# A change to a kernel

A Trainium2 kernel in raw Bass. Each change is traced through the code before it is run; then its result is given, and at the end why.

## The inputs

From the reference program:

~~~python
D_MODEL = 1024
BATCH = 1
SEQ = 256
DEPTH = 2
GRID_W = 64
N_Q_HEADS = 8
N_KV_HEADS = 2
HEAD_DIM = 64
Q_BLOCK = 128
ROPE_THETA = 10000.0
ATTN_WIDTH = N_Q_HEADS * HEAD_DIM
KV_WIDTH = N_KV_HEADS * HEAD_DIM
SGU_GROUPS = 8
SGU_WIDTH = 512
SGU_GROUP_DIM = SGU_WIDTH // SGU_GROUPS
SGU_CHUNK = 128
Q_END = ATTN_WIDTH
K_END = Q_END + KV_WIDTH
V_END = K_END + KV_WIDTH
Z_END = V_END + 2 * SGU_WIDTH
GA_END = Z_END + D_MODEL
IN_COLS = GA_END + D_MODEL
N_EXPERTS = 64
TOP_K = 8
N_GROUPS = 8
TOPK_GROUPS = 4
EXPERT_FF = 256
SHARED_FF = 256
ROUTED_SCALE = 2.5
MOE_BLOCK = 128
ALPHA = (2 * DEPTH) ** 0.25
BETA = (8 * DEPTH) ** -0.25
CTX_LEN = 256
N_MIXERS = 2
N_ATT = (DEPTH + 1) // 2
N_RWKV = DEPTH // 2
ATT_Q_HEADS = D_MODEL // HEAD_DIM
ATT_KV_HEADS = ATT_Q_HEADS // 4
ATT_GROUP = ATT_Q_HEADS // ATT_KV_HEADS
WINDOW = 128
BLOCK = 128
ROPE_BASE = 10000.0
RWKV_HEADS = D_MODEL // HEAD_DIM
DECAY_LORA = 64
ICLR_LORA = 64
GATE_LORA = 128
D_FF = 4 * D_MODEL
def setup_inputs(seed=0):
    out = dict(first_inputs(seed))
    for name, value in second_inputs(seed + 1).items():
        if name != "x":
            out[name + "_2"] = value
    return out
def setup_inputs(seed=0):
    import zlib
    import numpy as np
    out = dict(_drawn_inputs(seed))
    spreads = {}
    factors = {'q_scale': 8.0,
     'k_scale': 8.0,
     'sgu_ln_g': 8.0,
     'sgu_ln_b': 8.0,
     'b_spatial': 8.0,
     'w_branch_a': 2.785,
     'att_q_gain_2': 8.0,
     'att_k_gain_2': 8.0,
     'att_sink_2': 8.0,
     'rwkv_w1_2': 5.009,
     'rwkv_w2_2': 4.826,
     'rwkv_gn_g_2': 2.769,
     'rwkv_gn_b_2': 28.036}
    for name, (base, spread) in spreads.items():
        noise = np.random.default_rng([zlib.crc32(name.encode()), seed]).standard_normal(out[name].shape)
        drawn = base * np.exp(spread * noise) if base else spread * noise
        out[name] = jnp.asarray(drawn.astype(out[name].dtype))
    for name, factor in factors.items():
        out[name] = (out[name] * factor).astype(out[name].dtype)
    return out
~~~

## The kernel

This version passes the check below. Parts that the changes do not touch are left out, as marked.

~~~python
import math
from itertools import chain, groupby
from contextlib import ExitStack
import numpy as np
import concourse.bass as bass
from concourse import mybir
from concourse.alu_op_type import AluOpType as ALU
ACT = mybir.ActivationFunctionType
F32 = mybir.dt.float32
F32R = mybir.dt.float32r
AX = mybir.AxisListType.X
ALPHA = 4.0 ** 0.25
# ... lines 13 to 15 left out
NROUND = 7680
NAHEAD = 3
FORMS = {1: (128,), 2: (64, 64), 3: (64, 32, 32)}
PLAN = (2, 2, 3, 3, 3, 1, 2, 2, 3, 1, 3, 3, 3, 3, 1, 3, 2, 3, 3, 3, 3, 1, 3, 3, 2, 3)
FIRST = (16, 17, 18, 19)
NR = len(PLAN)
# ... lines 22 to 36 left out
class Values:
    def __init__(self):
        self.known, self.counting = {}, True
    def __getitem__(self, key):
        return self.known.get(key, (None, 1)) if self.counting else self.known[key]
    def last(self, *keys):
        return max((self[k] for k in keys), key=lambda x: x[1])
class Signal:
    def __init__(self, sem, at):
        self.sem, self.at, self.n = sem, at, 0
    def __call__(self, key=None, by=1):
# ... lines 48 to 53 left out
    def now(self):
        return self.sem, self.n
class Banks:
    def __init__(self, tiles):
        self.tiles, self.of = tiles, {}
        self.restart()
    def restart(self):
        self.freed, self.turn, self.among = [() for _ in self.tiles], 0, range(8)
# ... lines 62 to 65 left out
    def hold(self, i, key, *freed):
        old, self.freed[i], self.of[key] = self.freed[i], freed, self.tiles[i]
        return self.tiles[i], old
class Slots:
    def __init__(self, tiles, places, landed):
        self.places, self.tiles, self.landed, self.of, self.at = places, tiles, landed, {}, {}
# ... lines 72 to 77 left out
        old, self.used[i], self.of[key], self.at[key] = self.used[i], used, self.tiles[i], self.places[i]
# ... lines 79 to 88 left out
class ScalarSteps:
    def __init__(self, e, done):
        self.e, self.done = e, done
    def act(self, out, in_, func, key=None, bias=0.0, scale=1.0, accum=None):
        more = {} if accum is None else {"accum_out": accum}
        self.e.wait_ge(*self.done.now())
        self.e.activation(out, in_, func, bias=bias, scale=scale, **more).then_inc(*self.done(key))
    def cp(self, out, in_, key=None):
        self.act(out, in_, ACT.Copy, key)
    def fma(self, out, in_, scale, bias, key=None):
        self.act(out, in_, ACT.Identity, key, bias=bias, scale=scale)
class VectorSteps:
    def __init__(self, e, done):
        self.e, self.done = e, done
    def tt(self, out, a, b, op, key=None):
        self.e.wait_ge(*self.done.now())
        self.e.tensor_tensor(out, a, b, op).then_inc(*self.done(key))
    def stt(self, out, a, s, b, op0, op1, key=None):
        self.e.wait_ge(*self.done.now())
        self.e.scalar_tensor_tensor(out, a, s, b, op0, op1).then_inc(*self.done(key))
    def ts(self, out, a, s1, s2, op0, op1, key=None):
        more = (s1, None, op0) if op1 is None else (s1, s2, op0, op1)
        self.e.wait_ge(*self.done.now())
        self.e.tensor_scalar(out, a, *more).then_inc(*self.done(key))
    def fma(self, out, in_, scale, bias, key=None):
        self.ts(out, in_, scale, bias, ALU.mult, ALU.add, key)
    def red(self, out, a, op, key=None):
        self.e.wait_ge(*self.done.now())
        self.e.tensor_reduce(out, a, AX, op).then_inc(*self.done(key))
    def rcp(self, out, a, key=None):
        self.e.wait_ge(*self.done.now())
        self.e.reciprocal(out, a).then_inc(*self.done(key))
    def cp(self, out, a, key=None):
        self.e.wait_ge(*self.done.now())
        self.e.tensor_copy(out, a).then_inc(*self.done(key))
    def ms(self, out, value, key=None):
        self.e.wait_ge(*self.done.now())
        self.e.memset(out, value).then_inc(*self.done(key))
    def top8(self, out, a, key=None):
        self.e.wait_ge(*self.done.now())
        self.e.max(out, a).then_inc(*self.done(key))
    def drop8(self, out, vals, a, imm, key=None):
        self.e.wait_ge(*self.done.now())
        self.e.match_replace(out, vals, a, imm).then_inc(*self.done(key))
    def bns(self, out, a, key=None):
        self.e.wait_ge(*self.done.now())
        self.e.bn_stats(out, a).then_inc(*self.done(key))
    def bna(self, out, a, key=None):
        self.e.wait_ge(*self.done.now())
        self.e.bn_aggr(out, a).then_inc(*self.done(key))
    def scan(self, out, a, b, key=None):
# ... lines 140 to 145 left out
def f32(a):
    return a.bitcast(F32)
def group(pe, out, pairs, start=True, stop=True):
    ins = None
    for i, (a, b) in enumerate(pairs):
        ins = pe.matmul(out, a, b, start=start and i == 0, stop=stop and i == len(pairs) - 1)
    return ins
def program(nc, D, out):
    ctx = ExitStack()
    with ctx:
        def sb(name, n):
            return ctx.enter_context(nc.sbuf_tensor(name, [128, n], F32))
        at = Values()
# ... lines 159 to 165 left out
        XS = sb("XS", 2048)
# ... lines 167 to 173 left out
        mod1 = sb("mod1", 2 * 32)
# ... lines 175 to 178 left out
        small = sb("small", 512)
        routing = sb("routing", 832)
        gates = sb("gates", 2 * 1024)
        flags = ctx.enter_context(nc.sbuf_tensor("flags", [128, 320], mybir.dt.int32))
        kept = nc.dram_tensor("kept", (128, 3584), F32, kind="Internal").ap()
        psum = Banks([ctx.enter_context(nc.psum_tensor(f"ps{i}", [128, 512], F32)) for i in range(8)])
# ... lines 185 to 188 left out
        made = signal("pe_made")
        acted = signal("act_did")
        formed = signal("dve_did")
        filled = signal("pool_did")
        out_landed = signal("out_landed")
        tables = {name: signal("s_" + name) for name in
# ... lines 195 to 197 left out
        tiles = [arena[:, o:o + 2048] for o in place]
# ... lines 199 to 210 left out
        def vec(name, n=8):
            o = VO[name]
            return vecs[:, o:o + n]
        def keep_warm(pe, b, n):
            for _ in range(n):
                pe.matmul(b[:, 0:256], ident[:, :], condr[:, 0:256], start=True, stop=True)
# ... lines 217 to 223 left out
        def load(sp, key, used, src, parts=None, also=()):
# ... lines 225 to 230 left out
            dst = tile[:, 0:src.shape[1]] if parts is None else tile.rearrange("p (a b) -> p a b", a=parts)
            sp.dma_start(dst, src).then_inc(*weights.landed[i](key, 16))
        def freed(pe, old):
            for key in old:
                reach(pe, *at[key])
        def reach(pe, sem, n):
            if reached.get(sem, 0) < n:
                pe.wait_ge(sem, n)
                reached[sem] = n
        VECTORS = [(0, v) for v in range(6)] + [(1, v) for v in range(6)]
# ... lines 241 to 248 stand in the diff
            return range(first, first + PIECES_AT[l][i])
        def vector_at(l, i):
            return VECTORS_AT[l].get(i)
# ... lines 252 to 254 left out
        def partial_dve(dve, do, n):
            u, q, a, w = n // 4, n % 4, partial[n // 4 % 2], weights.of["mod piece", n]
            dve.wait_ge(*at["mod piece", n])
            if q == 0 and u - 2 >= FROM[0]:
                dve.wait_ge(*at["mod sums", u - 2])
# ... lines 260 to 265 left out
        def sums_of_partial_pe(pe, u):
# ... lines 267 to 279 left out
            ins.then_inc(*made(("mod sums", u)))
# ... lines 281 to 296 left out
        def turned_sums_pe(pe, u):
# ... lines 298 to 305 left out
            ins.then_inc(*made(("mod turned", u)))
        def mods_dve(dve, do, u):
            l, v = VECTORS[u]
            dve.wait_ge(*at["mod sums", u])
            if v in (2, 5):
                dve.wait_ge(*at["gate bias", l, v])
                for h in range(2):
                    dst = gate[v // 3][:, h * 512:h * 512 + 512]
# ... lines 314 to 463 left out
        def turned_pe(pe, l, which, ready):
            xk = XS[:, :].rearrange("p (t d k) -> p t k d", t=2, k=8)
            for k2 in range(4):
# ... lines 467 to 479 stand in the diff
                        ins = pe.transpose(psum.of["turned", l, which, k2][:, c:c + 128], xk[:, t, 2 * k2 + kk, :], ident[:, :])
# ... lines 481 to 487 stand in the diff
                if k // 2 % 2 != mine:
                    continue
                if k % 2 == 0:
# ... lines 491 to 501 stand in the diff
            do.bna(LN[1][:, i, :], LN[0][:, i, :, :], ("ln stats", key, i))
        def ln_rest(dve, do, key, t, g, bvec, dst, i):
            f = slice(i * 1024, i * 1024 + 1024)
            do.stt(t[:, f], t[:, f], LN[1][:, i, 0:1], g, ALU.subtract, ALU.mult)
# ... lines 506 to 511 stand in the diff
                do.act(LN[2][:, i:i + 1], LN[1][:, i, 1:2], ACT.Sqrt, ("ln root", key, i), bias=eps5[:, 0:1])
        def rope_dve(dve, do, key, src, tmp, nt, nh, gain, cs, sn, swap):
            ss = small[:, 64:64 + nt * nh].rearrange("p (t h) -> p t h", t=nt)
            do.tt(tmp, src, src, ALU.mult)
            do.red(ss, tmp, ALU.add, ("rms sum", key))
            dve.wait_ge(*at["rms root", key])
# ... lines 518 to 529 left out
        def rope_act(act, do, key, nt, nh):
            ss = small[:, 64:64 + nt * nh].rearrange("p (t h) -> p t h", t=nt)
            act.wait_ge(*at["rms sum", key])
# ... lines 533 to 684 left out
        def attend_act(act, H):
            do, name = ScalarSteps(act, acted), H.name
            for i in range(H.n + 2):
                for x in range(2):
                    h = 2 * i + x
                    for t in range(2):
                        if i < H.n:
# ... lines 692 to 696 left out
                            do.act(H.weights_of(h, t), H.scores_of(h, t), ACT.Exp, (name, "p", h, t), bias=H.low[:, n:n + 1],
                                   scale=0.125, accum=H.sums[:, n:n + 1])
                        if t == 0 and x < H.span(i - 1):
                            hh = 2 * i - 1
                            if i > 2:
                                act.wait_ge(*at[name, "values", i - 3, H.span(i - 3) - 1])
# ... lines 703 to 716 left out
        def ended(eng, name, *others):
            for other in others:
                eng.wait_ge(*at["end", name, other])
# ... lines 720 to 742 left out
        M = MixerMemory()
# ... lines 744 to 749 left out
        def mixer_pool(pool, l):
# ... lines 751 to 753 left out
            pool.dma_start(rw, D["router_w"][l]).then_inc(*tables["router"](None, 16))
            pool.dma_start(rb, D["router_b"][l].partition_broadcast(128)).then_inc(*tables["router"](("router", l), 16))
            for dst, src in ((M.gain, D["qk_gain"][l].partition_broadcast(128)), (M.tabs, D["rope1"]),
                             (M.sg, D["sgu_g"][l].partition_broadcast(128)),
                             (M.sbv, D["sgu_b"][l].partition_broadcast(128)),
                             (M.lg, D["ln1_g"][l].partition_broadcast(128)),
                             (M.lb, D["ln1_b"][l].partition_broadcast(128)), (M.ws, D["w_sp"][l])):
                pool.dma_start(dst, src).then_inc(*tables["mixer"](("mixer", l), 16) if dst is M.ws else tables["mixer"](None, 16))
        def gate_bias(pool, l, v):
            if l:
# ... lines 764 to 769 stand in the diff
                for n in range(4 * FROM[0]):
                    if n == XAT:
                        sp.dma_start(XS[:, :].rearrange("p (t n) -> p t n", t=2), D["x"].rearrange("(t p) n -> p t n", p=128)) \
                            .then_inc(*tables["x"]("x", 16))
# ... lines 774 to 787 left out
        def mixer_pe(pe, pump, l):
            reach(pe, *at["ident"])
            if l == 0:
                reach(pe, *at["cond rows"])
                b, old = psum.take("warm", "cond rows")
                freed(pe, old)
# ... lines 794 to 800 stand in the diff
                    keep_warm(pe, b, 2)
                    first_vectors_pe(pe, n)
# ... lines 803 to 818 stand in the diff
                w = weights.of["w_in", l, i].rearrange("p (k c) -> p k c", k=8)
                reach(pe, *at["w_in", l, i])
                for c in range(2):
                    b, old = psum.take(("gates", l, i, c), ("gates out", l, i, c))
                    freed(pe, old)
                    group(pe, b[:, 0:256], [(w[:, k, c * 128:c * 128 + 128], M.hv[:, k, :]) for k in range(8)]) \
                        .then_inc(*made(("gates", l, i, c)))
# ... lines 826 to 854 left out
            for a in range(2):
# ... lines 856 to 861 left out
                ins.then_inc(*made(("obT", l, a)))
# ... lines 863 to 887 left out
            end(("mixer", l), "pe", made)
        def mixer_act(act, l):
            do = ScalarSteps(act, acted)
            if l:
# ... lines 892 to 911 stand in the diff
            act.wait_ge(*at["obT", l, 1])
            do.cp(M.obT[:, 512:1024], psum.of["obT", l, 1][:, 0:512], ("obT out", l, 1))
            ln_act(act, do, ("mixer", l))
            end(("mixer", l), "act", acted)
        def mixer_dve(dve, pump, l):
# ... lines 917 to 924 left out
            def modulations(*steps_):
                for i in steps_:
                    if i and vector_at(l, i - 1) is not None:
                        turned_sums_dve(dve, do, vector_at(l, i - 1))
                    if i < 15:
                        for n in pieces_at(l, i):
                            partial_dve(dve, do, n)
                        if vector_at(l, i) is not None:
                            mods_dve(dve, do, vector_at(l, i))
            for i in range(3):
                modulations(i)
                for t in range(2):
                    dve.wait_ge(*at["pz", l, i, t])
                    do.cp(M.PQv[:, t, i * 256:i * 256 + 256], psum.of["pz", l, i, t][:, 0:256], ("pz out", l, i, t))
            def pairs(v):
                if len(v.shape) == 3:
                    w_ = v.rearrange("p h (j e) -> p h j e", e=2)
# ... lines 942 to 952 stand in the diff
            rz = small[:, 128:130]
            dve.wait_ge(*at["pz out", l, 6, 1])
            for t in range(2):
                do.bns(zs[:, t, 0:6], Zv[:, t, 512:1024])
                do.bna(zm[:, t, :], zs[:, t, 0:6], ("sgu stats", l) if t else None)
            dve.wait_ge(*at["sgu root", l])
# ... lines 959 to 977 left out
            dve.wait_ge(*at["obT", l, 0])
            do.cp(M.obT[:, 0:512], psum.of["obT", l, 0][:, 0:512], ("obT out", l, 0))
            dve.wait_ge(*at["gates out", l, 14, 1])
            for mt in range(8):
                b = psum.of["y", l, mt]
                dve.wait_ge(*at["y", l, mt])
# ... lines 984 to 989 stand in the diff
                    z = Zv[:, t, i * 256:i * 256 + 256]
                    dve.wait_ge(*at["mixed", l, i, t])
# ... lines 992 to 1026 left out
        E = ExpertMemory()
        ACC = 4
        EXTRA = (NEXTRA - 2, NEXTRA - 1)
        class ContextMemory:
            def __init__(self):
# ... lines 1032 to 1039 left out
                norm_rows = arena[:, NROUND + 2048:NROUND + 4096]
# ... lines 1041 to 1155 left out
        def early_act(act, do, l, p, x):
# ... lines 1157 to 1178 left out
            if kind == "keys":
                act.wait_ge(*at["c keys", n])
                do.act(CX.kv[:, 2 * n:2 * n + 2, :], b[:, :].rearrange("p (a t) -> p a t", a=2), ACT.Copy, ("c keys out", n),
                       scale=vec("k_gain", 1))
# ... lines 1183 to 1198 left out
        def early_dve(dve, do, l, p, x):
            kind, n = context_before(l, p, x)
            two = slice(2 * n, 2 * n + 2)
            if kind == "qkv" and n != 5:
                ss = CX.head_sums[n % 2]
                dve.wait_ge(*at["c root", n])
# ... lines 1205 to 1230 left out
            if kind == "values":
                dve.wait_ge(*at["c values", n])
                do.cp(CX.qv[:, n, :], b[:, 0:256], ("c o", n))
        def over(eng, done, l, block):
# ... lines 1235 to 1241 left out
            with eng.Else():
                if n:
                    eng.wait_ge(done.sem, n)
                eng.sem_inc(done.sem, done.n - n)
# ... lines 1246 to 1253 left out
        def rounds(l):
            for p in range(-1, NR):
                Q = (p + 3) // 2 if p % 2 else (p + 2) // 2
                ks = (range(4) if p % 2 else range(4, 8)) if Q < NQ else ()
                yield p, p + 1 if p < NR - 1 else None, Q, ks
        def moe_pool(pool, l):
            ended(pool, ("mixer", l), "pe", "act", "dve")
# ... lines 1261 to 1272 stand in the diff
                pool.dma_start(kept[:, 0:2048], CX.rows).then_inc(*tables["kept"](None, 16))
                pool.dma_start(kept[:, 2048:3072], gates[:, 0:1024]).then_inc(*tables["kept"](None, 16))
                pool.dma_start(kept[:, 3072:3584], rw).then_inc(*tables["kept"]("c kept", 16))
                pool.wait_ge(*at["c kept"])
        def expert_rows(eng, name, l, e, first=FIRST):
# ... lines 1278 to 1282 left out
        def moe_sp(sp, l):
            weights.size, weights.turn, weights.fresh = NRING + EXTRA[l], NRING, ("mixer", l)
            load(sp, ("ws_gate", l), ("shared gate", l), D["ws_gate"][l])
            for p, new, _, _ in rounds(l):
                if new == 2:
                    ended(sp, ("mixer", l), "pe", "act", "dve")
                    if l:
                        sp.wait_ge(*at["c kept"])
                        sp.dma_start(gates[:, 0:1024], kept[:, 2048:3072]).then_inc(*tables["rows"](None, 16))
                        sp.dma_start(CX.rows, kept[:, 0:2048]).then_inc(*tables["rows"]("c queries kept", 16))
                    else:
                        sp.dma_start(CX.rv, D["ctx"].rearrange("(t p) n -> p t n", p=128)).then_inc(*tables["rows"]("rows", 16))
                    sp.wait_ge(*at["ids", l])
                    if l:
                        sp.wait_ge(*at["scores", l])
                        sp.dma_start(rw, kept[:, 3072:3584]).then_inc(*tables["rows"]("c values kept", 16))
# ... lines 1299 to 1309 left out
                if new == SHARE:
                    load(sp, ("ws_up", l), ("shared up", l), D["ws_up"][l])
# ... lines 1312 to 1318 stand in the diff
            freed(pe, old)
            for t in range(2):
                ins = group(pe, b[:, t * 64:t * 64 + 64],
# ... lines 1322 to 1365 left out
            def gather(Q, k, i):
# ... lines 1367 to 1369 left out
                for kk in range(2):
                    ins = group(pe, b[:, kk * 256:kk * 256 + 256],
# ... lines 1372 to 1377 stand in the diff
            gather(0, 6, 1)
            b, old = psum.hold(ACC, ("sorted", l), ("ids", l))
# ... lines 1380 to 1397 left out
            for p, new, Q, ks in rounds(l):
# ... lines 1399 to 1487 left out
                if new == SHARE:
# ... lines 1489 to 1499 left out
                    for t in range(2):
                        for nh in range(2):
                            o = t * 1024 + nh * 512
                            pe.matmul(psum.tiles[ACC + t * 2 + nh][:, :], E.scaled, XS[:, o:o + 512], start=False, stop=False)
# ... lines 1504 to 1525 stand in the diff
        def moe_act(act, l):
            do = ScalarSteps(act, acted)
            ended(act, ("mixer", l), "pe", "dve")
# ... lines 1529 to 1532 left out
            act.wait_ge(*at["ln", ("mixer", l), 1])
# ... lines 1534 to 1542 left out
            def gather(Q, k):
# ... lines 1544 to 1547 left out
            for k in (0, 1, 4, 5):
                gather(0, k)
            if not l:
                context_rows_act(act, do)
# ... lines 1552 to 1558 stand in the diff
                if new is not None:
                    act.wait_ge(*at["up", l, new])
                    do.act(E.HA[:, 0:256], psum.of["gu", l, new][:, 0:256], ACT.Silu, ("ha", l, new))
# ... lines 1562 to 1575 left out
                early_act(act, do, l, p, 1)
                for k in ks[0:2]:
# ... lines 1578 to 1583 stand in the diff
                for w, same in groupby(zip(places_of(r), columns_of(r)), lambda c: c[1][1] - c[1][0]):
                    same = list(same)
# ... lines 1586 to 1592 left out
        def moe_dve(dve, l):
# ... lines 1594 to 1647 left out
            def gather(Q, k):
# ... lines 1649 to 1685 left out
            for p, new, Q, ks in rounds(l):
# ... lines 1687 to 1695 left out
                if p >= 0:
                    for nh in range(2):
                        dve.wait_ge(*at["yd", l, p, nh])
                        if p:
# ... lines 1700 to 1706 stand in the diff
                if new is not None:
                    dve.wait_ge(*at["ha", l, new])
# ... lines 1709 to 1734 left out
                if p >= 0 and p % 2 == 0 and p < NR - 4:
                    choose((p + 4) // 2)
                if p < 0 and l:
# ... lines 1738 to 1759 stand in the diff
            freed(pe, old)
            reach(pe, *at[key, "squared", s])
            group(pe, b[:, 0:256], [(ones[:, :], sq[:, k, :]) for k in range(8)]).then_inc(*made((key, "squares", s)))
        def norm_act(act, do, key, l, which, s, sq, R, AB, dst_of, *waits):
# ... lines 1764 to 1769 left out
        def norm_root(act, do, key, s, R):
            act.wait_ge(*at[key, "squares", s])
            do.act(R, psum.of[key, "squares", s][:, 0:256], ACT.Sqrt, (key, "root", s), bias=eps6[:, 0:1],
                   scale=1.0 / 1024)
# ... lines 1774 to 1781 left out
        def norm_factor(dve, do, key, l, which, s, R, AB):
            ab = AB[:, s * 8:s * 8 + 8]
            do.stt(ab, mv2[:, l, 3 * which + 1, :, s], 1.0, vec(f"n{which + 1}g{l}"), ALU.add, ALU.mult)
            dve.wait_ge(*at[key, "root", s])
# ... lines 1786 to 1791 left out
        def eighths_act(act, do, key, l, which, streams, m, added):
            for k in range(8):
                act.wait_ge(*at[*added, k])
# ... lines 1795 to 2164 left out
        class AttentionMemory:
# ... lines 2166 to 2188 left out
            def values(self, h, c):
                o = h // 4 * 64
                return self.PQv[:, c, 1280 + o:1344 + o] if c < 2 else CX.v[:, c - 2, o:o + 64]
        B = AttentionMemory()
# ... lines 2193 to 2198 left out
        def attention_pool(pool):
            ended(pool, ("moe", 1), "pe", "act", "dve")
            pool.dma_start(B.both_k_context, kept[:, 2048:3072].rearrange("p (a t) -> p a t", a=4)) \
                .then_inc(*tables["attention"](None, 16))
            pool.dma_start(B.gain, D["gain2"].partition_broadcast(128)).then_inc(*tables["attention"](None, 16))
            pool.dma_start(B.tabs, D["rope2"]).then_inc(*tables["attention"](None, 16))
            pool.dma_start(B.mask, D["mask"]).then_inc(*tables["attention"]("attention", 16))
# ... lines 2206 to 2224 left out
        def turning_pe(pe, s, src):
            sv = src.rearrange("p (t n) -> p t n", t=2)
            for k2 in range(4):
# ... lines 2228 to 2234 left out
                ins.then_inc(*made(("columns", s, k2)))
        def attention_pe(pe, pump):
# ... lines 2237 to 2244 left out
            reach(pe, *at["ctx"])
            turning_pe(pe, 1, weights.of["ctx"])
# ... lines 2247 to 2253 stand in the diff
            b, old = psum.take(("qkv", "squares", 0), ("qkv", "root", 0))
            freed(pe, old)
# ... lines 2256 to 2301 left out
            eighths_pe(pe, ("mlp", 0), [0], MLP[0])
            hidden_pe(pe, 0, 0, [(3,)])
# ... lines 2304 to 2309 stand in the diff
            act.wait_ge(*at["c values", 7])
            for k2 in range(4):
                act.wait_ge(*at["columns", 1, k2])
# ... lines 2313 to 2320 stand in the diff
            norm_root(act, do, "qkv", 0, B.R)
            for k in range(1, 8, 2):
# ... lines 2323 to 2340 left out
        def turned_heads(eng, do, a):
            eng.wait_ge(*at["qkT 2", a])
            dst = B.qv[:, a:a + 2, :] if a < 8 else B.kv[:, a - 8:a - 6, 0:256]
            do.cp(dst, psum.of["qkT 2", a][:, :].rearrange("p (a t) -> p a t", a=2), ("qkT 2 out", a))
        def attention_dve(dve, pump):
# ... lines 2346 to 2348 left out
            def context_added(mt):
                x = X[1][:, mt, :]
                dve.wait_ge(*at["columns out", 1, mt // 2])
                dve.wait_ge(*at["attended", mt, 1])
# ... lines 2353 to 2360 stand in the diff
                context_added(mt)
            eighths_dve(dve, do, "qkv", 0, 0, [0], B)
# ... lines 2363 to 2375 left out
            for i, t in BLOCKS:
# ... lines 2377 to 2387 left out
                dve.wait_ge(*at["head root", i, t])
# ... lines 2389 to 2406 left out
        class ScanMemory:
# ... lines 2408 to 2441 left out
            def values(self, q):
# ... lines 2443 to 2581 left out
        def spread_pe(pe, key, rows, ready, warm=0):
# ... lines 2583 to 2593 left out
        def spread_dve(dve, do, key, dst, done=None):
# ... lines 2595 to 2669 left out
        def mix(do, s, m, dst, ks=range(8)):
# ... lines 2671 to 2766 left out
        def scan_pe(pe, s, d):
# ... lines 2768 to 2827 left out
            for j, c, z, after in steps(s, d):
# ... lines 2829 to 2863 left out
                for lev in range(1, 5):
# ... lines 2865 to 2893 left out
                    else:
# ... lines 2895 to 2900 left out
                        values, = alternate(by_values(t))
# ... lines 2902 to 2905 left out
                last, = alternate(by_state(t))
# ... lines 2907 to 2911 left out
                last, = alternate(heads(b, m.Xt, m.T, cross=True))
# ... lines 2913 to 2917 left out
                last, = alternate(heads(b, m.GL[1], m.U1, cross=True))
                last.then_inc(*made(key("w")))
                yield
                if s == 0:
                    y = two_banks("y")
                    last, = alternate(read(y, m.GK, False))
# ... lines 2924 to 2926 left out
                last, = alternate(heads(b, m.Xt, m.T, cross=True))
                last.then_inc(*made(key("u")))
                if s == 0:
                    reach(pe, *at[key("y values")])
                    last, = alternate(read_state(y))
# ... lines 2932 to 2935 left out
                if carried:
# ... lines 2937 to 2939 left out
                    last, = alternate(to_state(dz))
                    last.then_inc(*made(key("dz")))
                if s == 0:
                    reach(pe, *at[key("y state")])
                    last, = alternate(read(y, m.GB, True))
                    last.then_inc(*made(key("y")))
                yield
        def scan_act(act, s, d):
# ... lines 2948 to 2960 left out
            for j, c, _, after in steps(s, d):
# ... lines 2962 to 2972 left out
                for lev in range(1, 5):
                    if (s, d, j) == (0, 0, 2):
                        act.wait_ge(*at["rk", lev])
                        for k in (2 * lev - 2, 2 * lev - 1):
                            do.act(R.bonus[:, k, :], R.bonus[:, k, :], ACT.Copy, ("bonus part", lev) if k % 2 else None,
                                   scale=vec("r_k")[:, k:k + 1])
# ... lines 2979 to 3266 left out
        def root_act(act, do, r):
            act.wait_ge(*at["var sums", r])
            do.act(R.var[r], banked(r, psum.of["var sums", r], 1)[:, 0, :], ACT.Sqrt, ("var root", r), bias=epsg[:, 0:1],
                   scale=1.0 / 64)
# ... lines 3271 to 3388 left out
        class HalfNorm:
            m = MLP[1]
            def dst(self, part, k):
# ... lines 3392 to 3571 left out
        def pool(gp):
            gp.memset(ident[:, :], 0.0).then_inc(*filled("zeros"))
            gp.wait_ge(*at["zeros"])
            gp.affine_select(out=ident[:, :], in_=ident[:, :], compare_op=ALU.not_equal, fill=1.0, base=0,
                             pattern=[[-1, 128]], channel_multiplier=1).then_inc(*filled("ident"))
            gp.dma_start(ltri, D["ltri"].partition_broadcast(128)).then_inc(*tables["ltri"]("ltri", 16))
            gp.dma_start(tri, D["tri"]).then_inc(*tables["tri"]("tri", 16))
            gp.wait_ge(*at["mod piece", 4 * FROM[0] - 1])
            mixer_pool(gp, 0)
            gate_bias(gp, 0, 2)
            gate_bias(gp, 0, 5)
            moe_pool(gp, 0)
# ... lines 3584 to 3589 stand in the diff
            rwkv_pool(gp)
            mlp_pool(gp, 1, ("read out added", 0, 1))
            rows_pool(gp)
# ... lines 3593 to 3596 left out
        at.counting = False
# ... lines 3598 to 3613 left out
def vi(v):
    return np.asarray(v).reshape(128, -1)
def vs(v):
    return np.ascontiguousarray(np.asarray(v).reshape(-1, 128).T)
def both(a, f):
    return np.stack([f(a[l]) for l in range(a.shape[0])])
def layout(I):
    I = {k: np.asarray(v) for k, v in I.items()}
# ... lines 3622 to 3625 left out
    def put(name, a):
        nonlocal n
        a = np.asarray(a, dtype=a.dtype)
        cols.append(a)
        off[name] = n
        n += a.shape[1]
    for l in range(2):
# ... lines 3633 to 3638 stand in the diff
        put(f"n1g{l}", vs(I["norm1_g_2"][l]))
        put(f"n2g{l}", vs(I["norm2_g_2"][l]))
# ... lines 3641 to 3650 left out
    put("q_gain", np.tile(np.asarray(I["att_q_gain_2"][0]), 2)[:, None])
    put("k_gain", np.tile(np.asarray(I["att_k_gain_2"][0]), 2)[:, None])
# ... lines 3653 to 3757 left out
    D, given = {}, {}
    for name, a in arrays.items():
        D[name] = nc.dram_tensor("in_" + name, a.shape, F32, kind="ExternalInput").ap()
# ... lines 3761 to 3766 left out
~~~

## The check

Each version is built for the chip and then run in the instruction-level simulator with its race detector on. The run must end, and the outputs must be finite and agree with the reference within bounds. A version can fail by a data race, a semaphore race, a deadlock, NaN or inf, wrong values, a read of memory that it has not written, or a refusal by the build. The simulator fills memory that was never written with NaN and refuses most reads of bytes that still belong to an earlier tile.

## Change 1, to the kernel above

~~~diff
--- before.py
+++ after.py
@@ -241,8 +241,8 @@
         FROM = (2, 8, 12)
         XAT = 5
         partial = [arena[:, ARENA - (NAHEAD + 1) * 2048 + i * 1024:ARENA - (NAHEAD + 1) * 2048 + i * 1024 + 1024] for i in range(2)]
-        PIECES_AT = ((1, 1, 1, 2, 2, 2, 2, 2, 2, 2, 2, 2, 2, 1, 0), (2, 2, 2, 2, 2, 2, 2, 2, 0, 0, 0, 0, 0, 0, 0))
-        VECTORS_AT = ({4: 2, 6: 3, 8: 4, 10: 5, 12: 6, 14: 7}, {3: 8, 5: 9, 7: 10, 9: 11})
+        PIECES_AT = ((1, 1, 2, 2, 1, 1, 2, 2, 2, 2, 2, 2, 2, 2, 0), (2, 2, 2, 2, 1, 1, 2, 2, 2, 0, 0, 0, 0, 0, 0))
+        VECTORS_AT = ({4: 2, 6: 3, 8: 4, 10: 5, 12: 6, 14: 7}, {3: 8, 5: 9, 8: 10, 10: 11})
         assert all(sum(PIECES_AT[l]) == 4 * len(VECTORS_AT[l]) == 4 * (FROM[l + 1] - FROM[l]) for l in range(2))
         def pieces_at(l, i):
             first = 4 * FROM[l] + sum(PIECES_AT[l][:i])
@@ -467,13 +467,14 @@
                 _, old = psum.take(("turned", l, which, k2), ("turned out", l, which, 2 * k2 + 1))
                 freed(pe, old)
             if l or which:
-                keep_warm(pe, psum.of["turned", l, which, 0], 7 if which else 14)
+                keep_warm(pe, psum.of["turned", l, which, 0], 7 if which else 8)
                 spare, old = psum.take(("turned warm", l, which))
                 freed(pe, old)
             for t in range(2):
-                if t and (l or which):
-                    keep_warm(pe, spare, 2 if which else 5)
-                reach(pe, *at[ready(t)])
+                if t and which:
+                    keep_warm(pe, spare, 2)
+                for key in ready(t):
+                    reach(pe, *at[key])
                 for k2 in range(4):
                     for kk in range(2):
                         c = kk * 256 + t * 128
@@ -481,7 +482,7 @@
                     if t:
                         ins.then_inc(*made(("turned", l, which, k2)))
             if l or which:
-                keep_warm(pe, spare, 6)
+                keep_warm(pe, spare, 6 if which else 1)
         def turned_out(eng, do, mine, dst, l, which):
             o = l * 32 + which * 16
             for k in range(8):
@@ -491,11 +492,16 @@
                     eng.wait_ge(*at["turned", l, which, k // 2])
                 do.fma(dst[:, k * 256:k * 256 + 256], psum.of["turned", l, which, k // 2][:, k % 2 * 256:k % 2 * 256 + 256],
                        mod1[:, o + 8 + k:o + 9 + k], mod1[:, o + k:o + k + 1], ("turned out", l, which, k))
+        def first_product(pe, l, out, pairs_of):
+            for n, k in enumerate((0, 2, 1, 3, 4, 6, 5, 7)):
+                reach(pe, *at["turned out", l, 0, k])
+                ins = pe.matmul(out, *pairs_of(k), start=n == 0, stop=n == 7)
+            return ins
         def turned_done(eng, l, which):
             eng.wait_ge(*at["turned out", l, which, 5])
             eng.wait_ge(*at["turned out", l, which, 7])
         LN = [small[:, 16:40].rearrange("p (t s c) -> p t s c", t=2, s=2), small[:, 48:52].rearrange("p (t c) -> p t c", t=2),
-              small[:, 52:54]]
+              small[:, 52:54], small[:, 54:56]]
         def ln_half(do, t, i, h):
             do.bns(LN[0][:, i, h, :], t[:, i * 1024 + h * 512:i * 1024 + h * 512 + 512])
         def ln_stats(do, key, i):
@@ -506,6 +512,24 @@
             dve.wait_ge(*at["ln root", key, i])
             do.rcp(LN[2][:, i:i + 1], LN[2][:, i:i + 1])
             do.stt(dst[:, f], t[:, f], LN[2][:, i:i + 1], bvec, ALU.mult, ALU.add, ("ln", key, i))
+        def ln_factors(dve, do, key, i):
+            rstd, shift = (LN[n][:, i:i + 1] for n in (2, 3))
+            dve.wait_ge(*at["ln root", key, i])
+            do.rcp(rstd, rstd)
+            do.ts(shift, LN[1][:, i, 0:1], rstd, -1.0, ALU.mult, ALU.mult, ("ln factors", key, i))
+        def normed_half(do, l, t, h):
+            dst = XS[:, t * 1024 + h * 512:t * 1024 + h * 512 + 512]
+            do.fma(dst, psum.tiles[ACC + t * 2 + h][:, :], LN[2][:, t:t + 1], LN[3][:, t:t + 1], ("ln", ("moe", l), t, h))
+            if at.counting:
+                at.known["sum out", l, t * 2 + h] = do.done.now()
+        def folded(do):
+            shift, scale, both_ = mod1[:, 32:40], mod1[:, 40:48], small[:, 132:140]
+            do.tt(both_, vec("ln2b0"), scale, ALU.mult)
+            do.tt(shift, shift, both_, ALU.add)
+            do.tt(scale, scale, vec("ln2g0"), ALU.mult)
+            if at.counting:
+                for v in range(2):
+                    at.known["mod", 0, 1, v, 3] = formed.now()
         def ln_act(act, do, key):
             for i in range(2):
                 act.wait_ge(*at["ln stats", key, i])
@@ -764,6 +788,11 @@
                 ended(pool, ("mixer" if v == 2 else "moe", 0), "dve")
             pool.dma_start(gate[v // 3], D["b_gate"][l][(v // 3) * 1024:(v // 3) * 1024 + 1024].partition_broadcast(128)) \
                 .then_inc(*tables[f"gate_bias_{v}"](("gate bias", l, v), 16))
+        def norm_rows(pool):
+            pool.wait_ge(*at["obT", 1, 1])
+            for i, name in enumerate(("ln2_g", "ln2_b")):
+                pool.dma_start(M.PP[:, i * 1024:i * 1024 + 1024], D[name][0].partition_broadcast(128)) \
+                    .then_inc(*tables["moe"]("ln2 rows" if i else None, 16))
         def mixer_sp(sp, pump, l):
             weights.size = NRING + NAHEAD
             if l == 0:
@@ -794,7 +823,7 @@
                 for n in range(XAT):
                     first_vectors_pe(pe, n)
                     keep_warm(pe, b, 2)
-            turned_pe(pe, l, 0, lambda t: ("ln", ("moe", l - 1), t) if l else "x")
+            turned_pe(pe, l, 0, lambda t: [("ln", ("moe", l - 1), t, h) for h in range(2)] if l else ["x"])
             if l == 0:
                 turned_sums_pe(pe, 0)
                 for n in range(XAT, 4 * FROM[0]):
@@ -803,16 +832,18 @@
                 turned_sums_pe(pe, 1)
                 b, old = psum.take("warm behind")
                 freed(pe, old)
-                keep_warm(pe, b, 3)
-            turned_done(pe, l, 0)
+                keep_warm(pe, b, 1)
             for i in range(7):
                 w = weights.of["w_in", l, i].rearrange("p (k c) -> p k c", k=8)
                 reach(pe, *at["w_in", l, i])
                 for t in range(2):
                     b, old = psum.take(("pz", l, i, t), ("pz out", l, i, t))
                     freed(pe, old)
-                    group(pe, b[:, 0:256], [(M.hv[:, k, t * 128:t * 128 + 128], w[:, k, :]) for k in range(8)]) \
-                        .then_inc(*made(("pz", l, i, t)))
+                    if i or t:
+                        ins = group(pe, b[:, 0:256], [(M.hv[:, k, t * 128:t * 128 + 128], w[:, k, :]) for k in range(8)])
+                    else:
+                        ins = first_product(pe, l, b[:, 0:256], lambda k: (M.hv[:, k, 0:128], w[:, k, :]))
+                    ins.then_inc(*made(("pz", l, i, t)))
                     if vector_at(l, i) is not None:
                         (turned_sums_pe if t else sums_of_partial_pe)(pe, vector_at(l, i))
             for i in range(7, 15):
@@ -892,20 +923,26 @@
                 ended(act, ("moe", l - 1), "pe", "dve")
             act.wait_ge(*mods(0, l, 0, 1))
             turned_out(act, do, 1, M.hT, l, 0)
-            for i in range(3, 7):
-                for t in range(2):
-                    act.wait_ge(*at["pz", l, i, t])
-                    do.act(M.Zv[:, t, (i - 3) * 256:(i - 3) * 256 + 256], psum.of["pz", l, i, t][:, 0:256], ACT.Gelu,
-                           ("pz out", l, i, t))
+            def value_gates(*steps_):
+                for i in steps_:
+                    for t in range(2):
+                        act.wait_ge(*at["pz", l, i, t])
+                        do.act(M.Zv[:, t, (i - 3) * 256:(i - 3) * 256 + 256], psum.of["pz", l, i, t][:, 0:256], ACT.Gelu,
+                               ("pz out", l, i, t))
+            def branch_gates(*steps_):
+                for i in steps_:
+                    for c in range(2):
+                        act.wait_ge(*at["gates", l, i, c])
+                        do.act(M.GSv[:, 2 * (i - 7) + c, :], psum.of["gates", l, i, c][:, 0:256], ACT.Sigmoid,
+                               ("gates out", l, i, c))
+            value_gates(3, 4)
             rope_act(act, do, ("mixer", l), 2, 10)
+            value_gates(5, 6)
+            branch_gates(7, 8)
             zm = small[:, 124:128].rearrange("p (t c) -> p t c", t=2)
             act.wait_ge(*at["sgu stats", l])
             do.act(small[:, 128:130], zm[:, :, 1], ACT.Sqrt, ("sgu root", l), bias=eps5[:, 0:1])
-            for i in range(7, 15):
-                for c in range(2):
-                    act.wait_ge(*at["gates", l, i, c])
-                    do.act(M.GSv[:, 2 * (i - 7) + c, :], psum.of["gates", l, i, c][:, 0:256], ACT.Sigmoid,
-                           ("gates out", l, i, c))
+            branch_gates(*range(9, 15))
             act.wait_ge(*at["qkT", l, 1])
             do.cp(M.qT[:, 512:1024], psum.of["qkT", l, 1][:, 0:512], ("qkT out", l, 1))
             attend_act(act, mixer_heads(l))
@@ -942,11 +979,12 @@
                     return w_[:, :, :, 0], w_[:, :, :, 1]
                 w_ = v.rearrange("p (j e) -> p j e", e=2)
                 return w_[:, :, 0], w_[:, :, 1]
-            modulations(3, 4, 5, 6, 7, 8)
+            modulations(3, 4)
             dve.wait_ge(*at["mixer", l])
             rope_dve(dve, do, ("mixer", l), M.q4, M.t4, 2, 10, M.g3, M.tb[:, 0], M.tb[:, 1], pairs)
             do.cp(M.TM[:, 0:512].rearrange("p (t g r d) -> p t g r d", t=2, g=2, r=2), bc(M.q4[:, :, 8:10, :], 3, 2),
                   ("roped", l))
+            modulations(5, 6, 7, 8)
             Zv = M.Zv
             zs = small[:, 100:124].rearrange("p (t c) -> p t c", t=2)
             zm = small[:, 124:128].rearrange("p (t c) -> p t c", t=2)
@@ -984,6 +1022,14 @@
                 do.tt(M.yv[:, mt, :], M.GSv[:, mt, :], b[:, 0:256], ALU.mult)
                 do.tt(M.GSv[:, 8 + mt, :], M.GSv[:, 8 + mt, :], b[:, 256:512], ALU.mult, ("y out", l, mt))
                 do.tt(M.yv[:, mt, :], M.yv[:, mt, :], M.GSv[:, 8 + mt, :], ALU.add, ("y done", l) if mt == 7 else None)
+            if l:
+                dve.wait_ge(*at["ln2 rows"])
+                for t in range(2):
+                    f = slice(t * 1024, t * 1024 + 1024)
+                    do.tt(XS[:, f], XS[:, f], M.PP[:, 0:1024], ALU.mult)
+                    do.tt(XS[:, f], XS[:, f], M.PP[:, 1024:2048], ALU.add)
+            else:
+                folded(do)
             dve.wait_ge(*at["mixer", l])
             for t in range(2):
                 for i in range(4):
@@ -1261,12 +1307,6 @@
             if l:
                 pool.dma_start(CX.sk, D["sink"].partition_broadcast(128)).then_inc(*tables["order"](None, 16))
             pool.dma_start(E.order, D["order"]).then_inc(*tables["order"](("order", l), 16))
-            if l:
-                pool.wait_ge(*at["c values", 7])
-            else:
-                pool.wait_ge(*at["c keys out", 1])
-            pool.dma_start(E.lg, D["ln2_g"][l].partition_broadcast(128)).then_inc(*tables["moe"](None, 16))
-            pool.dma_start(E.lb, D["ln2_b"][l].partition_broadcast(128)).then_inc(*tables["moe"](("moe", l), 16))
             if not l:
                 pool.wait_ge(*at["c out", 5])
                 pool.wait_ge(*at["c queries out", 3])
@@ -1312,7 +1352,7 @@
                     load(sp, ("ws_down", l), ("shared", l), D["ws_down"][l])
             weights.size = NRING
         def moe_pe(pe, l):
-            turned_pe(pe, l, 1, lambda t: ("ln", ("mixer", l), t))
+            turned_pe(pe, l, 1, lambda t: [("ln", ("mixer", l), t)])
             turned_done(pe, l, 1)
             reach(pe, *at["router", l])
             b, old = psum.hold(ACC, ("scores", l), ("scores out", l))
@@ -1372,6 +1412,9 @@
                                 [(x_.rearrange("p (t k d) -> p t k d", t=2, k=8)[:, t, k + kk, :],
                                   E.SelA[Q % 2][:, t * 256:t * 256 + 256]) for x_ in (E.XH, E.XL) for t in range(2)])
                 ins.then_inc(*made(("xe", l, Q, k)))
+            b, old = psum.hold(2, ("gather warm", l))
+            freed(pe, old)
+            keep_warm(pe, b, 3)
             gather(0, 0, 2)
             gather(0, 2, 3)
             gather(0, 4, 0)
@@ -1504,22 +1547,26 @@
                     reach(pe, *at["shared hw", l])
                     down(weights.of["ws_down", l]).then_inc(*made(("shared", l)))
                 early_pe(pe, l, p, 1)
+                def last_add(nh):
+                    reach(pe, *at["yf", l, p, nh])
+                    for t in range(2):
+                        pe.matmul(psum.tiles[ACC + t * 2 + nh][:, :], f32(E.ST[p % 2][:, t * 128:t * 128 + 128]),
+                                  E.YF[:, nh * 512:nh * 512 + 512], start=False, stop=True).then_inc(*made(("last added", l, nh, t)))
                 def add(nh):
                     reach(pe, *at["yl", l, p, nh])
                     for t in range(2):
                         for y_ in (E.YH, E.YL):
                             ins = pe.matmul(psum.tiles[ACC + t * 2 + nh][:, :], E.ST[p % 2][:, t * 128:t * 128 + 128],
-                                            y_[:, nh * 512:nh * 512 + 512], start=p == 0 and y_ is E.YH,
-                                            stop=p == NR - 1 and y_ is E.YL)
+                                            y_[:, nh * 512:nh * 512 + 512], start=p == 0 and y_ is E.YH, stop=False)
                     ins.then_inc(*made(("added", l, p, nh)))
                 if p >= 0:
-                    add(0)
+                    (add if new is not None else last_add)(0)
                 for nh in range(2):
                     if ks:
                         gather(Q, ks[2 * nh], 2 + nh)
                 early_pe(pe, l, p, 2)
                 if p >= 0:
-                    add(1)
+                    (add if new is not None else last_add)(1)
                 psum.among = (p % 2,)
             psum.among, psum.turn = range(8), 0
             end(("moe", l), "pe", made)
@@ -1552,7 +1599,7 @@
             for p, new, Q, ks in rounds(l):
                 early_act(act, do, l, p, 0)
                 if p >= 0:
-                    for nh in range(2):
+                    for nh in range(2 if new is not None else 0):
                         act.wait_ge(*at["yf", l, p, nh])
                         y = slice(nh * 512, nh * 512 + 512)
                         do.cp(E.YH[:, y], E.YF[:, y], ("yh", l, p, nh))
@@ -1578,6 +1625,9 @@
                     gather(Q, k)
                 early_act(act, do, l, p, 2)
             ln_act(act, do, ("moe", l))
+            for t in range(2):
+                act.wait_ge(*at["ln factors", ("moe", l), t])
+                normed_half(do, l, t, 1)
             end(("moe", l), "act", acted)
         def alike(Q):
             for r in (2 * Q, 2 * Q + 1):
@@ -1700,7 +1750,7 @@
                             dve.wait_ge(*at["added", l, p - 1, nh])
                         do.stt(E.YF[:, nh * 512:nh * 512 + 512], psum.of["yd", l, p, nh][:, :], E.ws[p % 2], gate[1][:, nh * 512:nh * 512 + 512],
                                ALU.mult, ALU.mult, ("yf", l, p, nh))
-                    for nh in range(2):
+                    for nh in range(2 if new is not None else 0):
                         y = slice(nh * 512, nh * 512 + 512)
                         dve.wait_ge(*at["yh", l, p, nh])
                         do.tt(E.YL[:, y], E.YF[:, y], f32(E.YH[:, y]), ALU.subtract, ("yl", l, p, nh))
@@ -1738,22 +1788,15 @@
                     do.ts(CX.sk, CX.sk, -1.0, None, ALU.mult, None)
                 if p < 0 and not l:
                     context_rows_dve(dve, do)
-            dve.wait_ge(*at["moe", l])
             for nh in range(2):
-                dve.wait_ge(*at["added", l, NR - 1, nh])
                 for t in range(2):
+                    dve.wait_ge(*at["last added", l, nh, t])
                     do.bns(LN[0][:, t, nh, :], psum.tiles[ACC + t * 2 + nh][:, :])
                     if nh:
                         ln_stats(do, ("moe", l), t)
             for t in range(2):
-                for nh in range(2):
-                    f = slice(nh * 512, nh * 512 + 512)
-                    do.stt(E.hT[:, t * 1024 + nh * 512:t * 1024 + nh * 512 + 512], psum.tiles[ACC + t * 2 + nh][:, :],
-                           LN[1][:, t, 0:1], E.lg[:, f], ALU.subtract, ALU.mult, ("sum out", l, t * 2 + nh))
-                dve.wait_ge(*at["ln root", ("moe", l), t])
-                do.rcp(LN[2][:, t:t + 1], LN[2][:, t:t + 1])
-                f = slice(t * 1024, t * 1024 + 1024)
-                do.stt(XS[:, f], E.hT[:, f], LN[2][:, t:t + 1], E.lb, ALU.mult, ALU.add, ("ln", ("moe", l), t))
+                ln_factors(dve, do, ("moe", l), t)
+                normed_half(do, l, t, 0)
             end(("moe", l), "dve", formed)
         def norm_pe(pe, key, s, sq, *waits):
             b, old = psum.take((key, "squares", s), (key, "root", s))
@@ -2247,7 +2290,8 @@
             reach(pe, *at["c o", 7])
             for mt in range(4):
                 projected(mt, 1, "context")
-            reach(pe, *at["ln", ("moe", 1), 1])
+            for h in range(2):
+                reach(pe, *at["ln", ("moe", 1), 1, h])
             turning_pe(pe, 0, XS[:, :])
             for mt in (4, 5):
                 projected(mt, 1, "context")
@@ -2304,6 +2348,11 @@
             b, old = psum.take(("mlp warm", 0))
             freed(pe, old)
             keep_warm(pe, b, 4)
+        def turned_tokens(eng, do, k2):
+            eng.wait_ge(*at["columns", 0, k2])
+            for k in (2 * k2, 2 * k2 + 1):
+                do.fma(B.xv[:, k, :], psum.of["columns", 0, k2][:, k % 2 * 256:k % 2 * 256 + 256], vec("ln2g1")[:, k:k + 1],
+                       vec("ln2b1")[:, k:k + 1], ("columns out", 0, k2) if k % 2 else None)
         def attention_act(act):
             do = ScalarSteps(act, acted)
             act.wait_ge(*at["yf", 1, NR - 1, 1])
@@ -2313,8 +2362,7 @@
                 do.cp(XC[:, k2 * 512:k2 * 512 + 512], psum.of["columns", 1, k2][:, :], ("columns out", 1, k2))
             ended(act, ("moe", 1), "dve")
             for k2 in (1, 3):
-                act.wait_ge(*at["columns", 0, k2])
-                do.cp(B.xT[:, k2 * 512:k2 * 512 + 512], psum.of["columns", 0, k2][:, :], ("columns out", 0, k2))
+                turned_tokens(act, do, k2)
             for k2 in range(4):
                 act.wait_ge(*at["columns out", 0, k2])
                 do.act(B.sq[0][:, 2 * k2:2 * k2 + 2, :], B.xv[:, 2 * k2:2 * k2 + 2, :], ACT.Square, ("qkv", "squared", 0, k2))
@@ -2353,8 +2401,7 @@
                 do.stt(x, psum.of["attended", mt, 1][:, 0:256], mv2[:, 0, 2, mt, 1:2], x, ALU.mult, ALU.add,
                        ("attention added", "context", mt))
             for k2 in (0, 2):
-                dve.wait_ge(*at["columns", 0, k2])
-                do.cp(B.xT[:, k2 * 512:k2 * 512 + 512], psum.of["columns", 0, k2][:, :], ("columns out", 0, k2))
+                turned_tokens(dve, do, k2)
             dve.wait_ge(*at["columns out", 0, 3])
             do.cp(XS[:, :], B.xT, "x turned")
             for mt in range(4):
@@ -3584,6 +3631,7 @@
             gate_bias(gp, 1, 2)
             mixer_pool(gp, 1)
             gate_bias(gp, 1, 5)
+            norm_rows(gp)
             moe_pool(gp, 1)
             attention_pool(gp)
             mlp_pool(gp, 0, ("attended", 1, 0))
@@ -3633,6 +3681,10 @@
         b = I["b_ada"][l].reshape(6, 1024)
         put(f"b_ada{l}", np.concatenate([vi(b[i]) for i in (0, 1, 3, 4)], 1))
         put(f"b_sp{l}", np.ascontiguousarray(I["b_spatial"][l].T))
+    put("ln2g0", vi(I["ln2_g"][0]))
+    put("ln2b0", vi(I["ln2_b"][0]))
+    put("ln2g1", vs(I["ln2_g"][1]))
+    put("ln2b1", vs(I["ln2_b"][1]))
     b2 = I["ada_b_2"]
     for l in range(2):
         put(f"b2_{l}", np.concatenate([vs(b2[l].reshape(6, 1024)[i]) for i in range(6)], 1))
~~~

### Trace

1. The hunks, in order.
- PIECES_AT, VECTORS_AT: the schedule of modulation pieces.
- turned_pe: warm counts, and `ready` returns lists.
- first_product replaces turned_done before the first pz.
- LN[3] is small 54:56. New: ln_factors, normed_half, folded (mod1 32:48, small 132:140).
- norm_rows: two DMAs into M.PP on tables["moe"].
- mixer_act is split into value_gates and branch_gates; the DVE rope moves ahead of modulations 5 to 8.
- mixer_dve: XS takes gain and bias in layer 1; folded runs in layer 0.
- moe_pool loses two waits and two loads.
- gather warm uses bank 2.
- last_add is an fp32 product for round NR-1; yh and yl are skipped there.
- The tail norm is shared by DVE and ACT.
- Attention applies ln2g1 and ln2b1 while turning; layout gains four vectors.

2. Do the piece sums hold? Layer 0: 1+1+2+2+1+1 = 8, plus eight 2s = 24 = 4·6. Layer 1: 8+1+1+6 = 16 = 4·4. The assert holds. Running totals in layer 0: 7 after step 4 (u=2 needs 4), 10 after 6 (needs 8), 14 after 8 (12), 18 after 10 (16), 22 after 12 (20), 24 after 14 (24). Layer 1: 8 after step 3 (4), 10 after 5 (8), 16 after 8 (12), 16 after 10 (16).

3. Can the two partial buffers stall? `dve.wait_ge(*at["mod sums", u - 2])` guards the first piece of u. In layer 0, u=4 starts at step 6 against sums 2 from step 4; u=5 at step 8 against sums 3 from step 6; u=7 at step 12 against sums 5 from step 10. In layer 1, u=10 starts at step 4 against sums 8 from step 3, and u=11 at step 7 against sums 9 from step 5. Every awaited sum belongs to an earlier step.

4. Does the new ACT and DVE order form a cycle? ACT does pz outs 3 and 4, then waits on "rms sum". DVE reaches the rope after modulations(3, 4), which need PE only up to i=4. PE's pz 3 and 4 outs are drained before the ACT wait, so the sum arrives. "rms root" returns to DVE; DVE then does modulations 5 to 8, needing PE at i=8, and ACT drains pz 5, 6 and gates 7, 8 before waiting on "sgu stats". DVE gives those stats after modulations(8). Nothing awaited sits behind its waiter.

5. first_product visits 0,2,1,3,4,6,5,7, each once, behind `reach(pe, *at["turned out", l, 0, k])`. Keys for all eight are made by turned_out. Both PE calls to turned_pe now pass lists. For l=1, which=0 the final `keep_warm(pe, spare, 6 if which else 1)` has spare defined under the same condition.

6. Is the folding algebra right? turned_out computes x·scale + shift. With x = n·g + b this is n·(g·scale) + (shift + b·scale). folded forms b·scale first, adds it, then scales. vi puts feature p·8+k at (p, k), and turned_pe splits XS as `(t d k)`, the same. Vectors 6 and 7 are made at steps 12 and 14, before folded on DVE. The overwritten "mod" keys carry the later count, so ACT's `act.wait_ge(*mods(0, l, 0, 1))` should wait for folded; the body of mods is left out.

7. Layer 1's residual needs full XS. M.PP is loaded after `pool.wait_ge(*at["obT", 1, 1])`, and PE matmuls complete in program order, so earlier PE reads of PP are finished. DVE waits "ln2 rows", both increments of 16. PE's transposes of XS precede "y", which DVE waited on. Pool reaches norm_rows after gate_bias(1, 5), which waits only on the end of moe 0: no circle. PP's other uses are left out.

8. last_add: at p=25 `new` is None, so YF is multiplied with `f32(E.ST[...])`, both fp32, `stop=True` on each of banks 4 to 7. Does ST have its writer ordered? It waited on yl and now waits on yf, both DVE; if DVE writes ST, yf follows it. The writer's line is left out. DVE's yf(25) still waits "added" 24. No printed line asks for yh, yl or added at 25.

9. Tail banks. DVE bns reads bank 4, then 6, while PE may write 5 and 7; each read waits its own "last added". The Trainium skill's PSUM page makes any two engines in one bank and quadrant an error. After the factors DVE reads banks 4 and 6, ACT reads 5 and 7, and ACT waits "ln factors", which DVE makes after its bns of 5 and 7. shift = mean·rstd·(-1); psum·rstd + shift is the normed value. VectorE takes two fp32 pointer scalars of one dtype and one PSUM tensor: legal. "sum out" is recorded under t·2+h, matching bank ACC+t·2+h. Next layer's PE waits both halves.

10. Attention: turning_pe takes contiguous columns, so vs layout matches ln2g1; the fma writes the same `B.xv` and the key sits on the odd k. `reach` on t=1 for h=0 and 1 covers t=0 on each engine's chain.

11. moe_pool's removed waits: "c keys out", 1 in layer 0 and "c values", 7 in layer 1. Nothing follows the second. After the first comes `pool.dma_start(kept[:, 2048:3072], gates[:, 0:1024])`, and attention later loads that range as both_k_context, so it holds the keys ACT writes to CX.kv. Is the read still ordered? It stands behind "c out", 5 and "c queries out", 3. If the queries are emitted after the keys on ACT, or behind PE banks freed by the keys, the order survives; if queries end first, the DMA may read early. context_before and the maker of "c queries out" are left out. The explicit queries wait after the old keys wait would be redundant were queries earlier on ACT, which leans towards queries last but does not settle it.

12. gather warm: `psum.hold(2, ...)` waits the old readers of bank 2, then PE overwrites in queue order. Small columns 54:56 and 132:140 collide with no printed range.

13. Weighing: schedule, algebra, banks and flags close. The riskiest access is Pool's read of gates[:, 0:1024] for kept, which rests on `pool.wait_ge(*at["c queries out", 3])` coming after the keys; a data race there is the leading alternative. No printed line shows a certain fault, so a pass is forecast with moderate confidence.

Verdict before the run: it passes the check (chance of passing: 62 in 100).

### Result

The version passed the check. It also gave the right result on a Trainium2 chip.

## Why change 1 passed

A near version deadlocked:

~~~text
DeadlockException: Deadlock detected!
simulate(): machine quiescent with 37 timeline(s) still parked — deadlock:
  Core 0: PE waits for DVE, DVE waits for PL, PL waits for PE.
  The program has branches, so an instruction said to be still to come may never run.
  Core 0: PE is stuck at I-13905 (Matmult, kernel.py:151): dve_did (Sem107) is 712 and must be >= 713. DVE I-43243 (TensorTensor, kernel.py:105) would add 1, but comes 1 instruction after I-43242, where DVE is stuck; 2097 more instructions would add to it.
  Core 0: DVE is stuck at I-43242 (EventSemaphore, j
~~~

From that version to this one:

~~~diff
--- before.py
+++ after.py
@@ -787,11 +787,11 @@
             if l:
                 ended(pool, ("mixer" if v == 2 else "moe", 0), "dve")
-            if l and v == 5:
-                pool.wait_ge(*at["obT", l, 1])
-                for i, name in enumerate(("ln2_g", "ln2_b")):
-                    pool.dma_start(M.PP[:, i * 1024:i * 1024 + 1024], D[name][0].partition_broadcast(128)) \
-                        .then_inc(*tables["moe"]("ln2 rows" if i else None, 16))
             pool.dma_start(gate[v // 3], D["b_gate"][l][(v // 3) * 1024:(v // 3) * 1024 + 1024].partition_broadcast(128)) \
                 .then_inc(*tables[f"gate_bias_{v}"](("gate bias", l, v), 16))
+        def norm_rows(pool):
+            pool.wait_ge(*at["obT", 1, 1])
+            for i, name in enumerate(("ln2_g", "ln2_b")):
+                pool.dma_start(M.PP[:, i * 1024:i * 1024 + 1024], D[name][0].partition_broadcast(128)) \
+                    .then_inc(*tables["moe"]("ln2 rows" if i else None, 16))
         def mixer_sp(sp, pump, l):
             weights.size = NRING + NAHEAD
@@ -3632,4 +3632,5 @@
             mixer_pool(gp, 1)
             gate_bias(gp, 1, 5)
+            norm_rows(gp)
             moe_pool(gp, 1)
             attention_pool(gp)
~~~

The fragile place is the Pool queue around layer 1's gate bias. `mods_dve` for v = 5 does `dve.wait_ge(*at["gate bias", l, v])`; in layer 1 that is u = 11, placed at step 10 by `10: 11`. PE reaches "obT" only later in the mixer, and needs DVE's results on the way.

In the near version `gate_bias` for l = 1, v = 5 first did `pool.wait_ge(*at["obT", l, 1])`, and only then issued the gate-bias DMA. Its message gives the ring: PE waits for DVE, DVE for PL, PL for PE. DVE's stuck line is cut off, so the exact waits are likely these: DVE on ("gate bias", 1, 5), Pool on ("obT", 1, 1), PE on `dve_did` 713, which the `TensorTensor` just after DVE's wait would add.

Here `gate_bias(gp, 1, 5)` issues its DMA first, and `norm_rows(gp)` takes the "obT" wait afterwards. DVE asks for "ln2 rows" only after the "y" loop, itself after its "obT" wait, so that edge closes no ring.

The deciding rule comes from code and message: a queue stopped at a wait issues nothing behind it, so a load needed before an event may not stand behind a wait for that event.

The trace in hindsight. The forecast was right. Step 7 decided it: "Pool reaches norm_rows after gate_bias(1, 5), which waits only on the end of moe 0: no circle." It did not spell out that DVE takes the gate bias at step 10, ahead of "obT". The recounted sums hold: 24 and 16 pieces, 26 rounds, banks 4 to 7.

Step 11 rested on left-out lines and a guess about ACT's order; the pass settles that no race was reported there, though the line that orders the read stays unseen. Steps 6, 7 and 8 also leaned on left-out bodies: `mods`, other uses of M.PP, the writer of ST. The chip's right result agrees with these, without naming their protecting lines.

To carry over. When a load is added to an in-order queue behind a wait on another engine, check which later loads on that queue that engine's progress needs, directly or through a third engine, before the awaited event.
